# A change to a kernel

A Trainium2 kernel in Tile for eight cores. Each change is traced through the code before it is run; then its result is given, and at the end why.

## The inputs

From the reference program:

~~~python
D_MODEL = 1024
BATCH = 1
SEQ = 512
DEPTH = 2
GRID_W = 64
CTX_LEN = 256
HEAD_DIM = 64
N_HEADS_A = 8
N_KV_A = 2
N_HEADS_B = 8
N_HEADS_C = 8
N_KV_C = 2
MIX_WIDTH = HEAD_DIM * (N_HEADS_A + N_HEADS_B + N_HEADS_C)
Q_BLOCK = 128
NB_ROWS = 8
NB_COLS = 16
WINDOW = 128
ROPE_THETA = 10000.0
EPS = 1e-6
IN_SIZES = (
    N_HEADS_A * HEAD_DIM, N_KV_A * HEAD_DIM, N_KV_A * HEAD_DIM,
    N_HEADS_B * HEAD_DIM, N_HEADS_B * HEAD_DIM, N_HEADS_B * HEAD_DIM,
    N_HEADS_C * HEAD_DIM, N_KV_C * HEAD_DIM, N_KV_C * HEAD_DIM,
    MIX_WIDTH,
)
IN_WIDTH = sum(IN_SIZES)
kernel_name = "hybrid_parallel_groups_flow_backbone"
_drawn_inputs = setup_float32
def setup_float32(seed: int = 0) -> dict:
    key = jax.random.key(0)
    ks = jax.random.split(key, 14)
    f32 = jnp.float32
    n_rel = (2 * NB_ROWS - 1, 2 * NB_COLS - 1)
    return {
        "x": jax.random.normal(ks[0], (BATCH, SEQ, D_MODEL), f32),
        "c": jax.random.normal(ks[1], (BATCH, D_MODEL), f32),
        "ctx": jax.random.normal(ks[2], (BATCH, CTX_LEN, D_MODEL), f32),
        "c_ctx": jax.random.normal(ks[3], (D_MODEL,), f32),
        "norm_w": 1.0 + 0.05 * jax.random.normal(ks[4], (DEPTH, D_MODEL), f32),
        "ada_w": jax.random.normal(ks[5], (DEPTH, D_MODEL, 3 * D_MODEL), f32) * D_MODEL ** -0.5,
        "ada_b": 0.02 * jax.random.normal(ks[6], (DEPTH, 3 * D_MODEL), f32),
        "w_in": jax.random.normal(ks[7], (DEPTH, D_MODEL, IN_WIDTH), f32) * D_MODEL ** -0.5,
        "w_out": jax.random.normal(ks[8], (DEPTH, MIX_WIDTH, D_MODEL), f32) * MIX_WIDTH ** -0.5,
        "q_norm_a": 1.0 + 0.05 * jax.random.normal(ks[9], (DEPTH, HEAD_DIM), f32),
        "k_norm_a": 1.0 + 0.05 * jax.random.normal(ks[10], (DEPTH, HEAD_DIM), f32),
        "rpb_b": 0.1 * jax.random.normal(ks[11], (DEPTH, N_HEADS_B) + n_rel, f32),
        "sink_c": 0.5 * jax.random.normal(ks[12], (DEPTH, N_HEADS_C), f32),
        "final_norm_w": 1.0 + 0.05 * jax.random.normal(ks[13], (D_MODEL,), f32),
    }
def setup_float32(seed=0):
    import zlib
    import numpy as np
    out = dict(_drawn_inputs(seed))
    spreads = {}
    factors = {'norm_w': 2.723,
     'ada_b': 2.702,
     'q_norm_a': 8.0,
     'k_norm_a': 8.0,
     'rpb_b': 8.0,
     'sink_c': 64.0}
    for name, (base, spread) in spreads.items():
        noise = np.random.default_rng([zlib.crc32(name.encode()), seed]).standard_normal(out[name].shape)
        drawn = base * np.exp(spread * noise) if base else spread * noise
        out[name] = __import__('jax').numpy.asarray(drawn.astype(out[name].dtype))
    for name, factor in factors.items():
        out[name] = (out[name] * factor).astype(out[name].dtype)
    return out
def setup_inputs():
    return {k: jnp.asarray(v).astype(jnp.bfloat16) for k, v in setup_float32(0).items()}
~~~

## The kernel

This version passes the check below. Parts that the changes do not touch are left out, as marked.

~~~python
import numpy as np
from concourse import mybir
import concourse.bass as bass
A = mybir.AluOpType
F = mybir.ActivationFunctionType
X = mybir.AxisListType.X
bf = mybir.dt.bfloat16
f16 = mybir.dt.float16
f32 = mybir.dt.float32
CORES = ("core_a", "core_b", "hbm")
G8 = [list(range(8))]
NEG = -1.0e30
def input_shard_spec():
    return {
# ... lines 15 to 17 left out
        "ada_b": (None, CORES),
# ... lines 19 to 21 left out
def _consts():
# ... lines 23 to 27 left out
    win = np.full((64, 64), NEG, np.float32)
# ... lines 29 to 32 left out
    mt = np.tile(win.T, (2, 1))
# ... lines 34 to 39 left out
    S = np.concatenate([-sin, sin], 1).reshape(4, 128, 64).transpose(1, 0, 2)
# ... lines 41 to 45 left out
class Buf:
    def __init__(self, tag, bufs, make):
        self.tag, self.bufs, self.make, self.t = tag, bufs, make, None
    def __call__(self):
        if self.t is None:
            self.t = self.make()
        return self.t
def _buf(key):
    k = key[0] if isinstance(key, tuple) else key
    return k if isinstance(k, Buf) else None
class Plan:
    LAT = 200.0
    SAME = {"PE": 0.0, "DVE": 130.0, "ACT": 190.0, "POOL": 100.0, "X": 0.0}
    def __init__(self):
        self.tasks = []
        self.fills = set()
    def add(self, eng, dur, fn, r=(), w=(), at=0.0, fill=False):
        if fill:
            self.fills.add(len(self.tasks))
        self.tasks.append((eng, float(dur), fn, tuple(r), tuple(w), float(at)))
    def run(self):
        n = len(self.tasks)
        deps = [set() for _ in range(n)]
        wr, rd = {}, {}
        for i, (eng, dur, fn, r, w, at) in enumerate(self.tasks):
            for k in r:
                deps[i] |= set(wr.get(k, ())[-1:])
                rd.setdefault(k, []).append(i)
            for k in w:
                deps[i] |= set(wr.get(k, ())[-1:]) | set(rd.get(k, ()))
                wr.setdefault(k, []).append(i)
                rd[k] = []
            deps[i].discard(i)
        succ = [[] for _ in range(n)]
        for i in range(n):
            for d in deps[i]:
                succ[d].append(i)
        def lat(a, b):
            ea, eb = self.tasks[a][0], self.tasks[b][0]
            return self.SAME[ea] if ea == eb else (0.0 if "X" in (ea, eb) else self.LAT)
        prio = [0.0] * n
        for i in reversed(range(n)):
            prio[i] = self.tasks[i][1] + max((lat(i, j) + prio[j] for j in succ[i]), default=0.0)
        users = {}
        bufs = [set() for _ in range(n)]
        for i, t in enumerate(self.tasks):
            for k in t[3] + t[4]:
                b = _buf(k)
                if b is not None:
                    bufs[i].add(b)
                    users.setdefault(b, []).append(i)
        for b in users:
            users[b] = sorted(set(users[b]))
        done, start = {}, {}
        free = {}
# ... lines 101 to 107 stand in the diff
                    if len(q) >= b.bufs:
                        old = q[-b.bufs]
                        if any(u not in done for u in users[old]):
                            return None
                        t = max([t] + [done[u] + (self.LAT if self.tasks[u][0] != self.tasks[i][0] else 0.0) for u in users[old]])
            return t
        alloc = set()
# ... lines 115 to 121 stand in the diff
                    continue
                eng = self.tasks[i][0]
                st = e if eng == "X" else max(e, free.get(eng, 0.0))
                seen.append((st, i))
                key = (st, -prio[i], i)
                if best is None or key < best[0]:
                    best = (key, i, st)
            assert best is not None, "no task can start"
            _, i, st = best
            eng, dur = self.tasks[i][0:2]
            if eng != "X":
                st0, lim = st, st + min(0.6 * dur, 250.0)
                for st2, j in seen:
                    if self.tasks[j][0] == eng and st2 < lim and prio[j] - (st2 - st0) > prio[i] - (st - st0):
                        i, st = j, st2
            left.discard(i)
            start[i], done[i] = st, st + self.tasks[i][1]
            free[self.tasks[i][0]] = done[i]
            for b in bufs[i]:
                if b not in alloc:
                    alloc.add(b)
                    order.setdefault(b.tag, []).append(b)
        for i in sorted(self.fills):
            eng, dur = self.tasks[i][0:2]
# ... lines 146 to 155 stand in the diff
        return max(done.values())
def kernel(tc, ins, outs):
    nc = tc.nc
    eye, small_np, cs_np = _consts()
    d_eye = nc.inline_tensor(eye, name="c_eye")
    d_small = nc.inline_tensor(small_np.astype(mybir.dt.np(bf)), name="c_small")
    d_cs = nc.inline_tensor(cs_np, name="c_cs")
    pools = []
    def pool(**kw):
        p = tc.sbuf_pool(**kw)
        pools.append(p)
# ... lines 167 to 169 left out
    pp = tc.psum_pool(name="ps", bufs=1)
    ps = pp.__enter__()
    def bank(tag, name, dt=f32, shape=None):
        return ps.tile(shape or [128, 512], dt, name=name, tag=tag, bufs=2)
    def one(name="one", dt=f32, shape=None):
        return bank("one", name, dt, shape)
    V, S, P, T, D = nc.vector, nc.scalar, nc.gpsimd, nc.tensor, nc.sync
    def after(inst, dep):
        tc.add_manual_dep(inst.ins, dep.ins.name, mybir.DependencyInfo(mybir.DependencyClass.Sync, mybir.DependencyReason.DATA), reason="order")
    dum = cst.tile([1, 2], f32, name="dum")
# ... lines 180 to 200 stand in the diff
    pid = D.partition_id()
    W = [cst.tile([128, 8, 768], bf, name=f"W{l}", tag=f"w{l}") for l in range(2)]
    kv = pid // 4
    def load_w(l, part):
        src = ins["w_in"][l].rearrange("(c p) n -> p c n", p=128)
        r64, g64 = pid * 64, kv * 64
        offs = [r64, r64 + 2304, r64 + 768, g64 + 512, g64 + 2816, r64 + 1280,
# ... lines 208 to 214 stand in the diff
    smallc = cst.tile([128, 512], bf, name="smallc")
    anti, mq, mtr = smallc[:, 0:128], smallc[:, 128:192], smallc[:, 192:256]
    tri = smallc[:, 256:512].rearrange("p (a b) -> p a b", a=2)
# ... lines 218 to 223 stand in the diff
    def loads_after_hx(dep):
        ds = [D.dma_start(out=smallc[:], in_=d_small[:])]
        ds += load_bias(0)
        ds += load_w(0, range(6, 12))
        ds.append(D.dma_start(out=snk[:], in_=ins["sink_c"][:, :].rearrange("l o -> o l").broadcast_to([128, 2])))
# ... lines 229 to 235 stand in the diff
            after(d, dep)
    HB = [[cst.tile([128, 14, 64], bf, name=f"HB{l}{q}", tag=("hb1" if q else f"hb0{l}")) for q in range(2)] for l in range(1)]
    BT = [cst.tile([128, 14, 64], bf, name=f"BT{l}") for l in range(2)]
    def load_bias(l):
        ds = []
        if l == 1:
            HB.append([cst.tile([128, 14, 64], bf, name=f"HB{l}{q}", tag=("hb1" if q else f"hb0{l}")) for q in range(2)])
        for q in range(2):
            for h in range(2):
# ... lines 245 to 247 left out
                ds.append(D.dma_start(out=HB[l][q][64 * h:64 * h + 64, :, :], in_=src))
        return ds
    def mask_q(l):
        P.tensor_tensor(HB[l][0][:], HB[l][0][:], mq.unsqueeze(1).broadcast_to([128, 14, 64]), A.add)
    def mask_t(l):
        P.tensor_tensor(BT[l][:], HB[l][1][:, ::-1, ::-1], mtr.unsqueeze(1).broadcast_to([128, 14, 64]), A.add)
    WO = [cst.tile([128, 3, 4, 1024], bf, name=f"WO{l}", tag=f"wo{l}") for l in range(2)]
    def load_wo(l):
        w = ins["w_out"][l]
        return [D.dma_start(out=WO[l][:, i], in_=w[512 * i:512 * i + 512, :].rearrange("(p d) n -> p d n", p=128)) for i in (1, 0, 2)]
    mhalf = cst.tile([128, 4], f32, name="mhalf")
    P.memset(mhalf[:], -0.5)
    onesb = cst.tile([128, 128], bf, name="onesb")
    P.memset(onesb[:], 1.0)
    epsc = cst.tile([128, 1], f32, name="epsc")
    P.memset(epsc[:], 1e-6)
# ... lines 264 to 270 stand in the diff
    idb = cst.tile([128, 128], bf, name="idb")
    idh = cst.tile([128, 128], f16, name="idh")
    nbT = cst.tile([128, 22], f32, name="nbT")
    modall = [cst.tile([128, 8, 3, 2], f32, name=f"modall{l}") for l in range(2)]
    sx = [cst.tile([128, 8, 2], f32, name=f"sx{l}") for l in range(2)]
    def mod_mm(l, pm):
        for j in range(3):
            for c in range(8):
                T.matmul(pm[:, 4 * j:4 * j + 4], lhsT=ada[l][:, c, 128 * j:128 * j + 128], rhs=ch[:, c, :], start=(c == 0), stop=(c == 7))
    def mod_sum(l, pm, m1, m2):
        pmv = pm[:, 0:12].rearrange("p (j e v) -> p j e v", j=3, e=2)
        V.tensor_tensor(m1[:], pmv[:, :, 0, :], nbT[:, 16 + 3 * l:19 + 3 * l].unsqueeze(2).broadcast_to([128, 3, 2]), A.add)
        return V.tensor_tensor(m2[:], pmv[:, :, 1, :], m1[:], A.add)
    def mod_scale(l):
        ma = modall[l][:].rearrange("p r j v -> p (r j) v")
        return V.scalar_tensor_tensor(sx[l][:], ma[:, 8:16, :], 1.0, nbT[:, 8 * l:8 * l + 8].unsqueeze(2).broadcast_to([128, 8, 2]), A.add, A.mult)
# ... lines 287 to 289 left out
    def rope_a(l):
        for q in range(2):
            P.tensor_tensor(CW[:, :, q, 0, :], cs[:, 0], wq32[:, l, q, :].unsqueeze(1).broadcast_to([128, 4, 64]), A.mult)
            for hf in range(2):
                a, b = 32 * hf, 32 - 32 * hf
                P.tensor_tensor(SW[:, :, q, 0, a:a + 32], cs[:, 1, :, a:a + 32], wq32[:, l, q, b:b + 32].unsqueeze(1).broadcast_to([128, 4, 32]), A.mult)
    XT = cst.tile([128, 8, 96], f32, name="XT")
    hTx = cst.tile([128, 8, 64], f16, name="hTx")
    hTc = cst.tile([128, 8, 32], f16, name="hTc")
# ... lines 299 to 307 left out
    RU = [cst.tile([128, 4, 96], f16, name=f"RU{h}") for h in range(3)]
# ... lines 309 to 319 left out
    def bc(ap, shape):
        return ap.broadcast_to(shape)
    def psum(tag, dt=f32, shape=None):
        return Buf(tag, 2, lambda: bank(tag, tag, dt, shape))
    def sbuf(tag, bufs, shape, dt):
        return Buf(tag, bufs, lambda: wrk.tile(shape, dt, name=tag, tag=tag, bufs=bufs))
    cx, xx = slice(64, 96), slice(0, 64)
    def h4(hf):
        return slice(4 * hf, 4 * hf + 4)
    def table(add, func, r, w):
        add("ACT", 1400, lambda: S.activation(dum[:, 0:1], dum[:, 1:2], func), r, w)
    def inv_rms(add, v, r):
        sl = (xx, cx)[v]
        n = sl.stop - sl.start
        pr = psum("one")
# ... lines 335 to 350 stand in the diff
        add("DVE", 85, lambda: V.scalar_tensor_tensor(cf[:], sg[:], 1.0, cc2[:], A.add, A.mult), ["sg", "cc2"], ["cf"])
        add("DVE", 77, lambda: V.tensor_scalar(cf2[:], cf[:], 0.5, 0.0, A.mult, A.add), ["cf"], ["cf2"])
        add("DVE", 77, lambda: V.tensor_copy(ch[:, :, 0:2].rearrange("p c v -> p v c"), cf2[:]), ["cf2"], ["ch0"])
        add("DVE", 85, lambda: V.tensor_tensor(ch[:, :, 2:4].rearrange("p c v -> p v c"), cf2[:], ch[:, :, 0:2].rearrange("p c v -> p v c"), A.subtract), ["ch0"], ["ch"])
        add("DVE", 135, lambda: V.tensor_copy(idb[:], idf[:]), ["idf"], ["idb"])
        pt = psum("one", bf, [128, 1024])
        add("PE", 20, lambda: T.transpose(pt()[:, 0:22], nb[0:22, :], idb[0:22, 0:22]), ["nb", "idb"], [pt])
        add("DVE", 88, lambda: V.tensor_copy(nbT[:], pt()[:, 0:22]), [pt], ["nbT"])
        pm = psum("one")
        m1, m2 = wrk.tile([128, 3, 2], f32, name="m1", bufs=1), cst.tile([128, 3, 2], f32, name="m2_0")
        add("PE", 620, lambda: mod_mm(0, pm()), ["ada", "ch"], [pm])
# ... lines 362 to 365 left out
        add("POOL", 60, send_mod, ["m2"], ["tm"])
        add("X", 3400, None, ["tm"], ["modall"])
        add("DVE", 85, lambda: mod_scale(0), ["modall"], ["sx"])
        px = [psum("st", bf, [128, 4, 96]) for _ in range(2)]
        for hf in range(2):
            def tr(hf=hf):
                for c in range(4):
                    T.transpose(px[hf]()[:, c, :], xl[:, 512 * hf + 128 * c:512 * hf + 128 * c + 128], idb[0:96, 0:96])
            add("PE", 330, tr, ["xl", "idb"], [px[hf]])
            add("ACT", 412, lambda hf=hf: S.activation(sqt[:, h4(hf), :], px[hf]()[:], F.Square, scale=1.0 / 32), [px[hf]], [("sq", hf)])
            add("DVE", 465, lambda hf=hf: V.tensor_copy(XT[:, h4(hf), :], px[hf]()[:]), [px[hf]], [("X", hf), (px[hf], "e")])
        for v in (1, 0):
            inv_rms(add, v, [("sq", 0), ("sq", 1)])
        ma = modall[0][:].rearrange("p r j v -> p (r j) v")
        tmp = sbuf("scr", 3, [128, 8, 96], f32)
        tmp2 = sbuf("scr", 3, [128, 8, 96], f32)
        xs = [("X", 0), ("X", 1)]
        add("DVE", 332, lambda: V.tensor_tensor(tmp()[:, :, cx], XT[:, :, cx], bc(rsb[:, cx].unsqueeze(1), [128, 8, 32]), A.mult), xs + [("rs", 1)], [(tmp, 1)])
        add("DVE", 602, lambda: V.tensor_tensor(tmp()[:, :, xx], XT[:, :, xx], bc(rsb[:, xx].unsqueeze(1), [128, 8, 64]), A.mult), xs + [("rs", 0)], [(tmp, 0)])
        add("DVE", 332, lambda: V.tensor_tensor(tmp2()[:, :, cx], tmp()[:, :, cx], bc(sx[0][:, :, 1:2], [128, 8, 32]), A.mult), [(tmp, 1), "sx"], [(tmp2, 1)])
        add("DVE", 335, lambda: V.tensor_tensor(hTc[:], tmp2()[:, :, cx], bc(ma[:, 0:8, 1:2], [128, 8, 32]), A.add), [(tmp2, 1)], ["hTc"])
        for c in range(8):
            if c < 4:
                add("ACT", 333, lambda c=c: S.activation(hTx[:, c, :], tmp()[:, c, xx], F.Identity, bias=ma[:, c, 0:1], scale=sx[0][:, c, 0:1]), [(tmp, 0), "sx"], [("hTx", c)])
            else:
                add("DVE", 223, lambda c=c: V.tensor_scalar(hTx[:, c, :], tmp()[:, c, xx], sx[0][:, c, 0:1], ma[:, c, 0:1], A.mult, A.add), [(tmp, 0), "sx"], [("hTx", c)])
# ... lines 392 to 394 left out
        hx = [("hTx", c) for c in range(8)]
        add("POOL", 60, lambda: send(1, HC, hTc), ["hTc"], ["HC"])
        add("POOL", 60, lambda: send(2, HX, hTx), hx + ["HC"], ["HX"])
        add("X", 4500, None, ["HC"], ["end"])
        add("X", 1500, None, ["HX"], ["end2"])
        table(add, F.Exp, [("sd", 0), ("sd", 1)] + hx[0:4], ["exp"])
        g = ["HX", "cs", "wqk"]
        add("POOL", 336, lambda: P.tensor_copy(wq32[:], wqk[:]), g, ["wq32"])
        add("POOL", 336, lambda: P.tensor_copy(CW[:, :, 0, 1, :], cs[:, 0]), g, ["CWc"])
        add("POOL", 336, lambda: P.tensor_copy(CW[:, :, 1, 1, :], CW[:, :, 0, 1, :]), g + ["CWc"], ["CWd"])
# ... lines 405 to 411 stand in the diff
        add = pl.add
        full = l == 0
        w = 96 if full else 64
        hx, vgw, late = (3200, 8500, 12000) if full else (3200, 0, 0)
        qk, sbs = {}, {}
        def project(t, p, a, cb=None):
            first = None
            for c in range(8):
                m = T.matmul(p()[:, 0:384], lhsT=ht(t, c), rhs=W[l][:, c, a:a + 384], start=(c == 0), stop=(c == 7))
                first = first or m
            if cb:
                cb(first)
# ... lines 424 to 439 left out
        def qk_post(j, nq):
# ... lines 441 to 447 left out
            add("ACT", 180 + 64 * nq, lambda: S.activation(sq()[:, :, q0:2, :], sb()[:, :, q0:2, 0, :], F.Square, scale=0.125), both, [sq])
            def red():
                V.tensor_reduce(ss()[:, :, q0:2], sq()[:, :, q0:2, :], axis=X, op=A.add)
                V.tensor_scalar(ss()[:, :, q0:2], ss()[:, :, q0:2], 1e-6, 0.0, A.add, A.add)
            add("DVE", 270 + 133 * nq, red, [sq], [ss])
            add("POOL", 300 + 330 * nq, lambda: P.tensor_tensor(rs()[:, :, q0:2], ss()[:, :, q0:2], mhalf[:, 0:2 * nq].rearrange("p (t q) -> p t q", t=2), A.pow), [ss], [rs])
            if t0 < 4:
                m2 = sbuf("rm2", 2, [128, 2, 2, 2, 64], f32)
                def swap():
                    for hf in range(2):
                        a, b = 32 * hf, 32 - 32 * hf
                        P.tensor_tensor(m2()[:].rearrange("p t q h d -> p (t q h) d")[:, :, a:a + 32],
                                        sb()[:].rearrange("p t q h d -> p (t q h) d")[:, :, b:b + 32],
                                        SW[:, t0:t0 + 2].rearrange("p t q h d -> p (t q h) d")[:, :, a:a + 32], A.mult)
                add("POOL", 1362, swap, both + ["SW"], [m2])
                add("DVE", 602, lambda: V.tensor_tensor(m1()[:].rearrange("p t q h d -> p (t q h d)"), sb()[:].rearrange("p t q h d -> p (t q h d)"),
                                                        CW[:, t0:t0 + 2].rearrange("p t q h d -> p (t q h d)"), A.mult), both + ["CW"], [m1])
                add("DVE", 335, lambda: V.tensor_tensor(m1()[:, :, :, 0, :], m1()[:, :, :, 0, :], m2()[:, :, :, 0, :], A.add), [m2], [m1])
                add("POOL", 680, lambda: P.tensor_tensor(q()[:, :, 1, :, :], m1()[:, :, :, 1, :], m2()[:, :, :, 1, :], A.add), [m1, m2], [(q, "C", 0), (q, "C", 1)])
            else:
                add("POOL", 350 * nq, lambda: P.tensor_tensor(m1()[:, :, q0:2, 0, :], sb()[:, :, q0:2, 0, :], bc(wq32[:, l, q0:2, :].unsqueeze(1), [128, 2, nq, 64]), A.mult), both, [m1])
            add("DVE", 70 + 133 * nq, lambda: V.tensor_tensor(q()[:, :, 0, q0:2, :], m1()[:, :, q0:2, 0, :], bc(rs()[:, :, q0:2].unsqueeze(3), [128, 2, nq, 64]), A.mult), [m1, rs], [(q, "A")])
        def qk_tr(j, nq, hs):
            t0, q = 2 * j, qk[j]
            n = len(hs)
            ptq = psum("one", f16, [128, n, 256])
            tk = slice(256 * j, 256 * j + 256)
# ... lines 475 to 488 left out
                    add("DVE", 198, lambda: V.tensor_scalar(QT[0:64, h0:h1, tk], ptq()[0:64, :, :], 0.125, 0.0, A.mult, A.add), [ptq], kq + [(ptq, "e")])
# ... lines 490 to 502 left out
            add("DVE", 270, lambda: V.scalar_tensor_tensor(gt[:, pos(t)[0], pos(t)[1], :], th()[:], 1.0, p()[:, 192:384], A.add, A.mult), [p, th], [("gt", t), (p, "e")])
# ... lines 504 to 507 left out
        def s_ctx(h, t):
            s = psum("s", f32, [128, 2, 256])
            def mm():
                for i in range(2):
                    T.matmul(s()[:, i, :], lhsT=QT[:, h, 128 * (t + i):128 * (t + i) + 128], rhs=KT[:, h, 512:768], start=True, stop=True)
            add("PE", 240, mm, [("QR", h), ("QT", h, t // 2), ("KT", h, 2)], [s])
            add("DVE", 598, lambda: V.tensor_reduce(mc[l][h][:, t:t + 2], s()[:], axis=X, op=A.max, negate=True), [s], [("mc", h, t)])
        def s_pass(h, t):
# ... lines 516 to 518 left out
            def mm():
                q = QT[:, h, 128 * t:128 * t + 128]
                T.matmul(s()[:, 0:n], lhsT=q, rhs=KT[:, h, 128 * lo:128 * hi], start=True, stop=(h == 0))
                if h == 1:
                    if t > 0:
                        T.matmul(s()[:, 0:128], lhsT=idb[:], rhs=tri[:, 0, :], start=False, stop=(t == 3))
                    if t < 3:
                        T.matmul(s()[:, n - 128:n], lhsT=idb[:], rhs=tri[:, 1, :], start=False, stop=True)
                if h == 2:
                    o = (6 - 2 * t) * 64
                    T.matmul(s()[:, 0:512], lhsT=anti, rhs=HB[l][0][:].rearrange("p d c -> p (d c)")[:, o:o + 512], start=False, stop=True)
            add("PE", (240, 260, 460)[h], mm, [("QR", h), ("QT", h, t // 2)] + all_k(h) + (["biasq"] if h == 2 else []), [s])
            add("DVE", 65 + 1.04 * n, lambda: V.tensor_reduce(mt[l][h][:, t:t + 1], s()[:, 0:n], axis=X, op=A.max, negate=True), [s], [("mt", h, t)])
        def rows(h, t0, n, key):
            pr = psum("one")
            def mm():
                for i in range(n):
                    T.matmul(pr()[0:65, 128 * i:128 * i + 128], lhsT=Mz[h][:, t0 + i, :], rhs=idh[:], start=True, stop=True)
# ... lines 537 to 541 left out
                add("DVE", 130, lambda: V.scalar_tensor_tensor(Mz[1][:, 0:4, 64], mt[l][1][:, 0:4], nsnk[:, l:l + 1], mc[l][1][:], A.min, A.min), r + ["snk"], [("Mz", h, 0)])
            else:
                add("DVE", 130, lambda: V.tensor_tensor(Mz[h][:, 0:4, 64], mt[l][h][:, 0:4], mc[l][h][:], A.min), r, [("Mz", h, 0)])
            rows(h, 0, 4, ("QR", h))
        def st_pass(h, k, PT):
# ... lines 547 to 550 left out
            def mm():
                T.matmul(s()[:, 0:n], lhsT=KT[:, h, 128 * k:128 * k + 128], rhs=QT[:, h, 128 * lo:128 * hi], start=True, stop=not masked)
                if masked and h == 2:
                    o = (6 - 2 * k) * 64
                    T.matmul(s()[:, 0:512], lhsT=idb[:], rhs=BTf[l][:, o:o + 512], start=False, stop=True)
                elif masked:
                    if k > 0:
                        T.matmul(s()[:, 0:128], lhsT=idb[:], rhs=tri[:, 0, :], start=False, stop=(k == 3))
                    if k < 3:
                        T.matmul(s()[:, n - 128:n], lhsT=idb[:], rhs=tri[:, 1, :], start=False, stop=True)
# ... lines 561 to 563 left out
        nb = nt // 2
        def normalise(h, y):
            rec = sbuf("rec", 3, [128, 2, 3], f32)
            yg = sbuf("yg", 2, [128, 2, 3, 64], f32)
            if h == 1:
# ... lines 569 to 573 left out
                add("DVE", 75, lambda: V.scalar_tensor_tensor(dn()[:, :, 0:nb], es()[:, :, 0:nb], 2.0, y()[:, :, :, 64], A.mult, A.add), [y, (es, 0), (es, 1)], [dn])
                add("DVE", 100, lambda: V.reciprocal(rec()[:, :, 0:nb], dn()[:, :, 0:nb]), [dn], [rec])
            else:
                add("DVE", 100, lambda: V.reciprocal(rec()[:, :, 0:nb], y()[:, :, :, 64]), [y], [rec])
            add("DVE", 65 + 67 * nt, lambda: V.tensor_tensor(yg()[:, :, 0:nb, :], y()[:, :, :, 0:64], gt[:, :, 0:nb, 64 * h:64 * h + 64], A.mult), [y] + [("gt", t) for t in range(nt)], [yg])
            for a in range(2):
                add("DVE", 65 + 67 * nb, lambda a=a: V.tensor_tensor(U16[:, a, 0:nb, h, :], yg()[:, a, 0:nb, :], bc(rec()[:, a, 0:nb].unsqueeze(2), [128, nb, 64]), A.mult), [yg, rec], [("U", h, a)])
        def weigh(h, PT, y):
            def mm():
                for t in range(4):
                    ks = [k for k in range(6) if h != 1 or k > 3 or abs(k - t) <= 1]
                    for i, k in enumerate(ks):
                        T.matmul(y()[:, pos(t)[0], pos(t)[1], :], lhsT=PT()[:, k, 128 * t:128 * t + 128], rhs=V1[l][:, k, h, :], start=(i == 0), stop=(i == len(ks) - 1))
            add("PE", 560 if h == 1 else 800, mm, [(PT, k) for k in range(6)] + [("V", t) for t in range(6)], [y])
        def ctx_scores(h, PC):
            s = psum("s", f32, [128, 2, 256])
            def mm1():
                for t in range(2):
                    T.matmul(s()[:, t, :], lhsT=QT[:, h, 512 + 128 * t:640 + 128 * t], rhs=KT[:, h, 512:768], start=True, stop=True)
            def mx():
                if h == 1:
                    V.tensor_reduce(mt[0][1][:, 4:6], s()[:], axis=X, op=A.max, negate=True)
                    V.tensor_scalar(Mz[1][:, 4:6, 64], mt[0][1][:, 4:6], nsnk[:, 0:1], 0.0, A.min, A.add)
                else:
                    V.tensor_reduce(Mz[h][:, 4:6, 64], s()[:], axis=X, op=A.max, negate=True)
            add("PE", 240, mm1, [("QRc", h), ("QT", h, 2), ("KT", h, 2)], [s])
            add("DVE", 860 if h == 1 else 598, mx, [s] + (["snk"] if h == 1 else []), [("Mz", h, 4)])
            rows(h, 4, 2, ("QRc", h))
            s2 = psum("st", f32, [128, 2, 256])
            def mm2():
                for i in range(2):
                    T.matmul(s2()[:, i, :], lhsT=KT[:, h, 512 + 128 * i:640 + 128 * i], rhs=QT[:, h, 512:768], start=True, stop=True)
            add("PE", 240, mm2, [("QRc", h), ("QT", h, 2), ("KT", h, 2)], [s2])
            add("ACT", 478, lambda: S.activation(PC()[:], s2()[:], F.Exp), [s2], [PC])
        def ctx_weigh(h, PC, y):
            def mm3():
                for t in range(2):
                    for i in range(2):
                        T.matmul(y()[:, t, 2, :], lhsT=PC()[:, i, 128 * t:128 * t + 128], rhs=V1[0][:, 4 + i, h, :], start=(i == 0), stop=(i == 1))
            add("PE", 140, mm3, [PC, ("V", 4), ("V", 5)], [y])
        def send_u(h):
            for k in range(2):
                pu = psum("s", f16, [64, 4, 96])
                def tr(k=k, pu=pu):
                    for t in ((0, 1, 4) if full else (0, 1)):
                        o = pu()[:, 2 * t:2 * t + 2, 0:64] if t < 4 else pu()[:, :, 64:96]
                        T.transpose(o, U16[:, k, min(t, 2), h, :], idh[:])
                add("PE", 200 if full else 140, tr, [("U", h, k)], [pu])
# ... lines 622 to 624 left out
                    add("DVE", 65 + 2.1 * w, lambda pu=pu: V.tensor_copy(SU[h][:, 4:8, 0:w], pu()[:, :, 0:w]), [pu], [("SU", h, 1)])
            def send():
                cc.remote_dma_broadcast_einops(RU[h][:, :, 0:w], SU[h][:, :, 0:w], remote_sem=cc.sems[h], rearrange="R (a b) S f -> S (R a) b f", sizes={"a": 16, "b": 4})
                cc.wait_inc(cc.sems[h], 16, acquire=[RU[h][:]])
            add("POOL", 60, send, [("SU", h, 0), ("SU", h, 1)], [("TU", h)])
            add("X", 1300, None, [("TU", h)], [("RU", h)])
        po = [psum("pp", f32, [128, 4, 96] if full else None) for _ in range(2)]
        def out_mm(h, hf, start, stop):
            i = (0, 2, 1)[h]
            def mm():
                if full:
                    for c in range(4):
                        n = 512 * hf + 128 * c
                        for d in range(4):
                            T.matmul(po[hf]()[:, c, :], lhsT=WO[0][:, i, d, n:n + 128], rhs=RU[h][:, d, :], start=(start and c == 0 and d == 0), stop=(stop and c == 3 and d == 3))
# ... lines 640 to 646 stand in the diff
        add("X", 0, None, [], [("ht", t) for t in range(4)], at=hx)
        add("X", 0, None, [], ["wvg"], at=vgw)
        for t in (4, 5, 0, 1, 2, 3):
            p = psum("pp")
            nq = 2 if full or t < 4 else 1
            add("PE", 1500 if t > 3 else 1300, lambda t=t, p=p, nq=nq: project(t, p, 0 if nq == 2 else 192, on_first if t == 4 else None), [("ht", t)], [p])
            qk_evac(t, p, nq)
            if nq == 1:
                v_post(t, p, 192)
        for j in (2, 0, 1):
            qk_tr(j, 2 if full or j < 2 else 1, (2,))
        if full:
            add("X", 0, None, [], ["hb0"], at=6500)
            add("POOL", 1650, lambda: mask_q(0), ["hb0"], ["biasq"])
            add("POOL", 1650, lambda: mask_t(0), ["hb0"], ["biast"])
        for j in (2, 0, 1):
            qk_post(j, 2 if full or j < 2 else 1)
            qk_tr(j, 2 if full or j < 2 else 1, (0, 1))
        for t in ((4, 5, 0, 1, 2, 3) if full else (0, 1, 2, 3)):
            vg(t)
        if full:
            def sinks():
                V.tensor_scalar(nsnk[:], snk[:], -1.0, 0.0, A.mult, A.add)
                V.tensor_copy(sinkf[:], snk[:])
            add("X", 0, None, [], ["snk0"], at=late)
            add("DVE", 130, sinks, ["snk0"], ["snk"])
        heads = (2, 0, 1)
        for h in heads:
# ... lines 675 to 682 left out
            y = psum("one", f32, [128, 2, nb, 65])
            PC = sbuf("PC", 1, [128, 2, 256], f16)
            if full:
# ... lines 686 to 691 left out
        if full:
            pm = psum("one")
            m1, m2 = wrk.tile([128, 3, 2], f32, name="m1", bufs=1), cst.tile([128, 3, 2], f32, name="m2_1")
            add("X", 0, None, [], ["ada1"], at=16000)
            add("PE", 750, lambda: mod_mm(1, pm()), ["ada1"], [pm])
            add("DVE", 300, lambda: mod_sum(1, pm(), m1, m2), [pm], ["m2"])
            def send_mod():
                cc.remote_dma_broadcast_einops(modall[1][:], m2[:], remote_sem=cc.sems[3], repeat="R p j v -> S p R j v")
                cc.wait_inc(cc.sems[3], 16, acquire=[modall[1][:]])
# ... lines 701 to 707 stand in the diff
            def gate_row():
# ... lines 709 to 719 stand in the diff
                P.tensor_copy(gb()[:, :, xx], bc(ma[:, 16:24, 0:1], [128, 8, 64]))
                P.tensor_copy(gb()[:, :, cx], bc(ma[:, 16:24, 1:2], [128, 8, 32]))
            add("POOL", 890, gate_cols, [], [gb], at=16000)
        else:
# ... lines 724 to 729 stand in the diff
                        T.matmul(po[hf]()[0:64, 128 * c:128 * c + 128], lhsT=res[k][:, 4 * hf + c, :], rhs=idb[:], start=(c == 0 and k == 0), stop=False)
            for hf in range(2):
                add("PE", 450, lambda hf=hf: residual(hf), ["r0", "r1"] + [("V", t) for t in range(4)] + [("gt", t) for t in range(4)], [po[hf]])
        add("X", 0, None, [], ["wo"], at=20000 if full else 16000)
        for h in heads[0:2]:
            for hf in range(2):
                out_mm(h, hf, h == heads[0], False)
        for hf in range(2):
            out_mm(heads[2], hf, False, True)
        if full:
            table(add, F.Sqrt, last + [("SU", 1, 0)], ["sqrt"])
            ma = modall[1][:].rearrange("p r j v -> p (r j) v")
            tmp = sbuf("scr", 3, [128, 8, 96], f32)
            tmp2 = sbuf("scr", 3, [128, 8, 96], f32)
            for v, sl in ((1, cx), (0, xx)):
                wd = sl.stop - sl.start
                for hf in range(2):
                    add("DVE", 65 + 4.2 * wd, lambda hf=hf, sl=sl: V.tensor_tensor(tmp2()[:, h4(hf), sl], po[hf]()[:, :, sl], gb()[:, h4(hf), sl], A.mult), [po[hf], gb], [(tmp2, v, hf)])
                parts = [slice(0, 8)] if v else [h4(0), h4(1)]
                for k, c in enumerate(parts):
                    n = c.stop - c.start
                    src = [(tmp2, v, 0), (tmp2, v, 1)] if v else [(tmp2, v, k)]
                    add("DVE", 65 + 1.04 * n * wd, lambda c=c, sl=sl: V.tensor_tensor(XT[:, c, sl], tmp2()[:, c, sl], XT[:, c, sl], A.add), src, [("X", v, k)])
                    add("ACT", 95 + 0.83 * n * wd, lambda c=c, sl=sl: S.activation(sqt[:, c, sl], XT[:, c, sl], F.Square, scale=1.0 / 32), [("X", v, k)], [("sq", v, k)])
                inv_rms(add, v, [("sq", v, k) for k in range(len(parts))])
            add("DVE", 332, lambda: V.tensor_tensor(tmp()[:, :, cx], XT[:, :, cx], bc(sx[1][:, :, 1:2], [128, 8, 32]), A.mult), [("X", 1, 0), "sx1"], [(tmp, 1)])
            add("DVE", 332, lambda: V.tensor_tensor(tmp()[:, :, cx], tmp()[:, :, cx], bc(rsb[:, cx].unsqueeze(1), [128, 8, 32]), A.mult), [("rs", 1)], [(tmp, 1)])
            add("DVE", 335, lambda: V.tensor_tensor(hTc[:], tmp()[:, :, cx], bc(ma[:, 0:8, 1:2], [128, 8, 32]), A.add), [(tmp, 1)], ["hTc"])
# ... lines 758 to 770 stand in the diff
            ns = [slice(512 * hf, 512 * hf + 512) for hf in range(2)]
            fz = [sbuf("scr", 3, [64, 512], f32) for _ in range(2)]
            for hf in range(2):
                add("ACT", 615, lambda hf=hf: S.activation(sqt[0:64].rearrange("p c t -> p (c t)")[:, 0:512], po[hf]()[0:64, :], F.Square, scale=1.0 / 32, accum_out=ssx[:, hf:hf + 1]), [po[hf]], [("ss", hf), (po[hf], "s")])
                add("DVE", 602, lambda hf=hf: V.tensor_tensor(fz[hf]()[:], po[hf]()[0:64, :], fw[:, ns[hf]], A.mult), [po[hf], (po[hf], "s")], [fz[hf]])
            add("DVE", 130, lambda: V.tensor_scalar(ssx[:, 2:3], ssx[:, 0:1], ssx[:, 1:2], 1e-6, A.add, A.add), [("ss", 0), ("ss", 1)], ["ms"])
            add("POOL", 505, lambda: P.tensor_tensor(ssx[:, 3:4], ssx[:, 2:3], mhalf[0:64, 0:1], A.pow), ["ms"], ["rs"])
            add("ACT", 520, lambda: S.activation(fin[:, 0:512], fz[0]()[:], F.Copy, scale=ssx[:, 3:4]), [fz[0], "rs"], ["f0"])
            add("DVE", 396, lambda: V.tensor_scalar(fin[:, 512:1024], fz[1]()[:], ssx[:, 3:4], 0.0, A.mult, A.add), [fz[1], "rs"], ["f1"])
        return pl
    def exchange_h():
        with tc.collective(replica_groups=G8, shared_outs=[HX[:], HC[:]], sems=2) as cc:
            r1, r2 = cc.sems
            cc.remote_dma_broadcast_einops(HC[:], hTc[:], remote_sem=r1, repeat="R p c t -> S p c R t")
            cc.remote_dma_broadcast_einops(HX[:], hTx[:], remote_sem=r2, repeat="R p c t -> S p c R t")
            cc.wait_inc(r1, 16, acquire=[HC[:]])
            cc.wait_inc(r2, 16, acquire=[HX[:]])
    P.memset(KT[64:65, :, :], 1.0)
    for l in range(2):
        P.memset(V1[l][:, :, :, 64:65], 2.0)
    d_gate = nc.dram_tensor("d_gate", [1024], f32)
    gbc = cst.tile([128, 1024], f32, name="gbc")
    WOg = WO[1][:].bitcast(f16)
# ... lines 794 to 799 stand in the diff
        with tc.collective(replica_groups=G8, shared_outs=[modall[0][:], HC[:], HX[:]], sems=3) as cc:
            start_plan(cc).run()
        for l in range(2):
            with tc.collective(replica_groups=G8, shared_outs=[RU[h][:] for h in range(3)] + ([modall[1][:]] if l == 0 else []), sems=4 - l) as cc:
                layer_plan(l, cc, loads_layer1 if l else loads_after_hx).run()
            if l == 0:
                exchange_h()
    allf = [cst.tile([64, 8, 512], bf, name=f"allf{hf}", tag=("wo0", "w0")[hf]) for hf in range(2)]
    with tc.collective(replica_groups=G8, shared_outs=[a[:] for a in allf], sems=2) as cc:
        for hf in range(2):
            cc.remote_dma_broadcast_einops(allf[hf][:], fin[:, 512 * hf:512 * hf + 512], remote_sem=cc.sems[hf], repeat="R p f -> S p R f")
        for hf in range(2):
            cc.wait_inc(cc.sems[hf], 16, acquire=[allf[hf][:]])
    for hf in range(2):
        n = slice(512 * hf, 512 * hf + 512)
        D.dma_start(out=outs[0][0].rearrange("(r t) n -> t r n", r=8)[:, :, n], in_=allf[hf][:])
    pp.__exit__(None, None, None)
    for p in reversed(pools):
        p.__exit__(None, None, None)
~~~

## The check

Each version is built for the chip and then run in the instruction-level simulator with its race detector on. The run must end, and the outputs must be finite and agree with the reference within bounds. A version can fail by a data race, a semaphore race, a deadlock, NaN or inf, wrong values, a read of memory that it has not written, or a refusal by the build. The simulator fills memory that was never written with NaN and refuses most reads of bytes that still belong to an earlier tile. Tile gives a tile its slot at its first write; tiles of one tag take their slots in the order in which the code first writes them, while other ready work may be reordered; a deadlock over slots is found when the kernel is built.

## Change 1, to the kernel above

~~~diff
--- before.py
+++ after.py
@@ -101,7 +101,7 @@
         order = {}
         left = set(range(n)) - self.fills
         def earliest(i):
-            t = max([self.tasks[i][5]] + [done[d] + lat(d, i) for d in deps[i]])
+            t = max([self.tasks[i][5]] + [done[d] + lat(d, i) for d in deps[i] if d in done])
             for b in bufs[i]:
                 if b not in alloc:
                     q = order.get(b.tag, [])
@@ -115,7 +115,7 @@
         while left:
             best, seen = None, []
             for i in left:
-                if any(d not in done for d in deps[i]):
+                if any(d not in done and d not in self.fills for d in deps[i]):
                     continue
                 e = earliest(i)
                 if e is None:
@@ -146,10 +146,13 @@
             t = max([self.tasks[i][5]] + [done[d] + lat(d, i) for d in deps[i]])
             for a, b in sorted((start[j], done[j]) for j in start if self.tasks[j][0] == eng):
                 if b > t:
-                    if a >= t + dur + 100.0:
+                    if a >= t + dur + (100.0 if eng == "POOL" else 0.0):
                         break
                     t = b
             start[i], done[i] = t, t + dur
+            print("FILL", i, eng, dur, round(t), [round(start[j]) for j in succ[i]])
+        for j in sorted(range(n), key=lambda i: (start[i], i)):
+            if self.tasks[j][0]=="PE" and j not in self.fills: print("PE", j, round(start[j]), round(done[j]), self.tasks[j][4][:1])
         for i in sorted(range(n), key=lambda i: (start[i], i)):
             if self.tasks[i][2] is not None:
                 self.tasks[i][2]()
@@ -180,21 +183,21 @@
     V.memset(dum[:], 1.0)
     cc2 = cst.tile([128, 2, 8], bf, name="cc2")
     S.dma_start(out=cc2[:, 0, :], in_=ins["c"][0].rearrange("(p c) -> p c", p=128))
-    S.dma_start(out=cc2[:, 1, :], in_=ins["c_ctx"][:].rearrange("(p c) -> p c", p=128))
+    D.dma_start(out=cc2[:, 1, :], in_=ins["c_ctx"][:].rearrange("(p c) -> p c", p=128))
     ada = [cst.tile([128, 8, 384], bf, name="ada0", tag="ada")]
     D.dma_start(out=ada[0][:], in_=ins["ada_w"][0].rearrange("(p c) n -> p c n", p=128))
     idf = cst.tile([128, 128], f32, name="idf")
     S.dma_start(out=idf[:], in_=d_eye[:])
+    S.activation(dum[:, 0:1], dum[:, 1:2], F.Tanh)
     nb = cst.tile([28, 128], bf, name="nb")
-    S.dma_start(out=nb[0:16, :], in_=ins["norm_w"][:, :].rearrange("l (c p) -> (l c) p", p=128))
-    S.dma_start(out=nb[16:22, :], in_=ins["ada_b"][:, :].rearrange("l (j p) -> (l j) p", p=128))
-    S.activation(dum[:, 0:1], dum[:, 1:2], F.Tanh)
+    D.dma_start(out=nb[0:16, :], in_=ins["norm_w"][:, :].rearrange("l (c p) -> (l c) p", p=128))
+    D.dma_start(out=nb[16:22, :], in_=ins["ada_b"][:, :].rearrange("l (j p) -> (l j) p", p=128))
     xl = cst.tile([96, 1024], bf, name="xl", tag="xl")
     D.dma_start(out=xl[0:64, :], in_=ins["x"][0])
     D.dma_start(out=xl[64:96, :], in_=ins["ctx"][0])
     wqk = cst.tile([128, 2, 2, 64], bf, name="wqk")
-    D.dma_start(out=wqk[:, :, 0, :], in_=ins["q_norm_a"][:, :].rearrange("(o l) d -> o l d", o=1).broadcast_to([128, 2, 64]))
-    D.dma_start(out=wqk[:, :, 1, :], in_=ins["k_norm_a"][:, :].rearrange("(o l) d -> o l d", o=1).broadcast_to([128, 2, 64]))
+    for i, k in enumerate(("q_norm_a", "k_norm_a")):
+        P.dma_start(out=wqk[:, :, i, :], in_=ins[k][:, :].rearrange("(o l) d -> o l d", o=1).broadcast_to([128, 2, 64]))
     cs = cst.tile([128, 2, 4, 64], f32, name="cs")
     stg = cst.tile([1, 2, 592], bf, name="stg")
     V.memset(stg[:], 0.0)
@@ -208,7 +211,6 @@
                 g64 + 640, g64 + 2944, r64 + 1792, r64 + 3072, r64 + 4096, r64 + 3584]
         return [D.dma_start(out=W[l][:, :, 64 * i:64 * i + 64], in_=src[:, :, bass.ds(offs[i], 64)]) for i in part]
     load_w(0, range(2))
-    D.dma_start(out=cs[:].rearrange("p a b c -> p (a b c)"), in_=d_cs[:])
     for l in range(2):
         D.dma_start(out=stg[0:1, l, 48:513], in_=ins["rpb_b"][l, 0].rearrange("(o d) j -> o (d j)", o=1))
     d_stg = nc.dram_tensor("d_stg", [2, 592], bf)
@@ -218,6 +220,7 @@
     snk = cst.tile([128, 2], bf, name="snk")
     def loads_after_mod(dep):
         ds = load_w(0, range(2, 6))
+        ds.append(D.dma_start(out=cs[:].rearrange("p a b c -> p (a b c)"), in_=d_cs[:]))
         ds.append(D.dma_start(out=d_stg[:, :].rearrange("(o l) j -> o l j", o=1), in_=stg[:]))
         for d in ds:
             after(d, dep)
@@ -229,7 +232,6 @@
         ada.append(cst.tile([128, 8, 384], bf, name="ada1", tag="ada"))
         ds.append(D.dma_start(out=ada[1][:], in_=ins["ada_w"][1].rearrange("(p c) n -> p c n", p=128)))
         ds += load_wo(0)
-        ds += load_wo(1)
         ds += load_bias(1)
         ds += load_w(1, range(12))
         for d in ds:
@@ -264,7 +266,6 @@
     KT = cst.tile([128, 3, 768], f16, name="KT")
     QT = cst.tile([128, 3, 768], f16, name="QT")
     V.memset(KT[64:128], 0.0)
-    V.memset(QT[64:128], 0.0)
     Mz = [cst.tile([128, 6, 65], f16, name=f"Mz{h}") for h in range(3)]
     V1 = [cst.tile([128, 6, 3, 65], f16, name=f"V1{l}") for l in range(2)]
     ch = cst.tile([128, 8, 4], f16, name="ch")
@@ -335,16 +336,22 @@
         def mm():
             for c in range(8):
                 T.matmul(pr()[:, 0:n], lhsT=onesb[:], rhs=sqt[:, c, sl], start=(c == 0), stop=(c == 7))
-        add("PE", 300, mm, r, [pr])
+        add("PE", 300, mm, r, [pr, ("pr", v)])
         add("ACT", 145 + 0.83 * n, lambda: S.activation(sd[:, sl], pr()[:, 0:n], F.Sqrt, bias=epsc[:]), [pr, "sqrt"], [("sd", v)])
         add("DVE", 65 + 6.3 * n, lambda: V.reciprocal(rsb[:, sl], sd[:, sl]), [("sd", v)], [("rs", v)])
+    def warm(add, n, r):
+        pw = psum("pp")
+        def mm():
+            for _ in range(n):
+                T.matmul(pw()[:], lhsT=onesb[:], rhs=W[0][:, 0, 0:512], start=True, stop=True)
+        add("PE", 430 * n, mm, r, [pw])
     def start_plan(cc):
         pl = Plan()
         add = pl.add
         sg = cst.tile([128, 2, 8], f32, name="sg")
         cf = cst.tile([128, 2, 8], f32, name="cf")
         cf2 = cst.tile([128, 2, 8], f32, name="cf2")
-        for k, t in (("cc2", 2600), ("idf", 3000), ("ada", 4500), ("nb", 3500), ("xl", 5300), ("wqk", 5600), ("cs", 9700)):
+        for k, t in (("cc2", 2300), ("idf", 5000), ("ada", 4900), ("nb", 5000), ("xl", 5400), ("wqk", 6600), ("cs", 11000)):
             add("X", 0, None, [], [k], at=t)
         add("ACT", 110, lambda: S.activation(sg[:], cc2[:], F.Tanh, scale=0.5), ["cc2"], ["sg"])
         table(add, F.Sqrt, ["sg"], ["sqrt"])
@@ -405,7 +412,9 @@
         add("POOL", 680, lambda: [P.tensor_copy(SW[:, :, q, 1, :], cs[:, 1]) for q in range(2)], g, ["SWc"])
         add("POOL", 3000, lambda: rope_a(0), ["wq32"] + g, ["CWa"])
         add("POOL", 1000, lambda: [P.memset(m[:], 0.0) for m in Mz], g, ["Mz"])
-        add("DVE", 135, lambda: V.tensor_copy(idh[:], idf[:]), ["idf", "hTc"], ["idh"])
+        add("DVE", 135, lambda: V.tensor_copy(idh[:], idf[:]), ["idf"] + hx, ["idh"])
+        add("DVE", 1207, lambda: V.memset(QT[64:128], 0.0), hx, ["qz"])
+        warm(add, 10, [("pr", 0)])
         return pl
     def layer_plan(l, cc, on_first):
         pl = Plan()
@@ -640,7 +649,7 @@
                 else:
                     for d in range(4):
                         T.matmul(po[hf]()[0:64, :], lhsT=RU[h][:, d, 0:64], rhs=WOg[:, i, d, 512 * hf:512 * hf + 512], start=False, stop=(stop and d == 3))
-            add("PE", 700 if full else 880, mm, [("RU", h), "wo"], [po[hf]])
+            add("PE", 700 if full else 880, mm, [("RU", h), "wo"] + ([] if full else [("wg", i, hf, d, q) for d in range(4) for q in range(2)]), [po[hf]])
         if not full:
             add("POOL", 1400, lambda: P.memset(QT[64:65, :, 0:512], 0.0), [], [("QR", h) for h in range(3)])
         add("X", 0, None, [], [("ht", 4), ("ht", 5)])
@@ -701,7 +710,7 @@
             add("POOL", 60, send_mod, ["m2"], ["tm"])
             add("X", 1700, None, ["tm"], ["modall1"])
             add("DVE", 85, lambda: mod_scale(1), ["modall1"], ["sx1"])
-            add("X", 0, None, [], ["hb1"], at=45000)
+            add("X", 0, None, [], ["hb1"], at=28000)
             add("POOL", 1650, lambda: mask_q(1), ["hb1"], ["biasq1"], fill=True)
             add("POOL", 1650, lambda: mask_t(1), ["hb1"], ["biast1"], fill=True)
             add("POOL", 3000, lambda: rope_a(1), [], ["CW", "SW"], at=20000)
@@ -709,11 +718,6 @@
                 D.dma_start(out=d_gate[:].rearrange("(c p) -> p c", p=128), in_=modall[1][:].rearrange("p r j v -> p (r j) v")[:, 16:24, 0])
                 D.dma_start(out=gbc[:], in_=d_gate[:].rearrange("(o n) -> o n", o=1).broadcast_to([128, 1024]))
             add("X", 5000, gate_row, ["modall1"], ["gbc"])
-            for j, i in enumerate((1, 0, 2)):
-                for hf in range(2):
-                    for d in range(4):
-                        n = slice(512 * hf, 512 * hf + 512)
-                        add("POOL", 1150, lambda i=i, d=d, n=n: P.tensor_tensor(WOg[:, i, d, n], WO[1][:, i, d, n], gbc[:, n], A.mult), ["gbc"], [], at=31000 + 6000 * j, fill=True)
             gb = sbuf("scr", 3, [128, 8, 96], f32)
             def gate_cols():
                 ma = modall[0][:].rearrange("p r j v -> p (r j) v")
@@ -724,6 +728,13 @@
             res = [cst.tile([128, 8, 64], bf, name=f"res{i}") for i in range(2)]
             add("POOL", 520, lambda: P.tensor_copy(res[0][:], XT[:, :, xx]), [], ["r0"], at=17000)
             add("POOL", 1000, lambda: P.tensor_tensor(res[1][:], XT[:, :, xx], res[0][:], A.subtract), ["r0"], ["r1"])
+            for j, i in enumerate((1, 0, 2)):
+                for hf in range(2):
+                    for d in range(4):
+                        for q in range(2 if j == 2 else 1):
+                            n = slice(512 * hf, 512 * hf + 512) if j < 2 else slice(512 * hf + 256 * q, 512 * hf + 256 * q + 256)
+                            eng, e = ((P, "POOL"), (V, "DVE"))[j == 2]
+                            add(e, 1150 if e == "POOL" else 332, lambda i=i, d=d, n=n, eng=eng: eng.tensor_tensor(WOg[:, i, d, n], WO[1][:, i, d, n], gbc[:, n], A.mult), ["r1"] if j < 2 else [], [("wg", i, hf, d, q)], at=9000 + 4000 * j, fill=True)
             def residual(hf):
                 for c in range(4):
                     for k in range(2):
@@ -758,13 +769,16 @@
             add("X", 6500, None, ["hTc"], ["end"])
             for hf in range(2):
                 add("DVE", 331, lambda hf=hf: V.tensor_tensor(tmp()[:, h4(hf), xx], XT[:, h4(hf), xx], bc(rsb[:, xx].unsqueeze(1), [128, 4, 64]), A.mult), [("rs", 0), ("X", 0, hf)], [(tmp, 0, hf)])
-            for c in (0, 4, 1, 5, 2, 6, 3, 7):
+            for c in (0, 4, 3, 7, 1, 5, 2, 6):
                 r = [(tmp, 0, c // 4), "sx1"]
-                if c < 4:
+                if c in (3, 7):
+                    add("POOL", 300, lambda c=c: P.tensor_scalar(hTx[:, c, :], tmp()[:, c, xx], sx[1][:, c, 0:1], ma[:, c, 0:1], A.mult, A.add), r, [("hTx", c)])
+                elif c < 4:
                     add("ACT", 333, lambda c=c: S.activation(hTx[:, c, :], tmp()[:, c, xx], F.Identity, bias=ma[:, c, 0:1], scale=sx[1][:, c, 0:1]), r, [("hTx", c)])
                 else:
                     add("DVE", 223, lambda c=c: V.tensor_scalar(hTx[:, c, :], tmp()[:, c, xx], sx[1][:, c, 0:1], ma[:, c, 0:1], A.mult, A.add), r, [("hTx", c)])
             hx_ = [("hTx", c) for c in range(8)]
+            warm(add, 7, [("pr", 0), "hTc"])
             add("X", 3000, None, hx_, ["end2"])
             table(add, F.Exp, [("sd", 0), ("sd", 1)] + hx_, ["exp"])
         else:
@@ -794,6 +808,8 @@
     fin = cst.tile([64, 1024], bf, name="fin")
     fw = cst.tile([64, 1024], bf, name="fw", tag="xl")
     def loads_layer1(first):
+        for d in load_wo(1):
+            after(d, first)
         after(D.dma_start(out=fw[:], in_=ins["final_norm_w"][:].rearrange("(o n) -> o n", o=1).broadcast_to([64, 1024])), first)
     E = mybir.EngineType
     with tc.manual_schedule(engines={E.PE, E.Activation, E.DVE, E.Pool}):
~~~

### Trace

1. The diff, in order.
- `earliest` and the ready test ignore predecessors that are in `fills`. The gap margin is 100 only on POOL. Two prints are added.
- Opening loads: `c_ctx` and `nb` move to the sync queue, and `wqk` moves to gpsimd. The Tanh moves earlier. The `cs` load moves into `loads_after_mod`.
- `load_wo(1)` leaves `loads_after_hx` for `loads_layer1`.
- The `QT[64:128]` memset becomes a DVE task, and `idh` waits for `hx`.
- `inv_rms` also writes key `("pr", v)`. `warm` is new: PSUM tag `pp`, operands `onesb` and `W[0][:, 0, 0:512]`.
- The start `at` times change. `warm(add, 10, ...)` goes into `start_plan`, and `warm(add, 7, ...)` goes into the end of layer 0.
- `out_mm` of layer 1 gains `("wg", ...)` reads. The `WOg` scaling moves from layer 0 to layer 1 as fills, with 16 on POOL and 16 half-size ones on DVE.
- `hTx` chunks 3 and 7 go to POOL in layer 0's ending.

2. The opening loads. Each tile keeps its name and its bytes: `cc2[:, 1, :]`, `nb[0:16]`, `nb[16:22]`, `wqk[:, :, i, :]`. The gpsimd DMA is plain and needs no transpose, so a software queue may carry it. Tile orders the reads behind the loads, whatever the plan's guessed times are. The PE transpose reads `nb[0:22, :]`, and rows 0 to 21 are all written. Nothing is found here.

3. `cs`. Its readers in the start plan are POOL tasks with `g = ["HX", "cs", "wqk"]`. The new loader is `loads_after_mod`, whose call site is in left-out lines. By its name and its `after(d, dep)` it belongs to the modulation step, ahead of HX. The deciding call is not printed, so nothing is charged to it.

4. QT's memset. Is any of rows 64:128 read before it? The printed QT uses are in `layer_plan`, which runs after `start_plan(cc).run()` has issued every start task. `QT[0:64, ...]` is written in `qk_tr` there. The memset comes first in program order, and that closes it.

5. `warm` in `start_plan`. The call passes `n=10` and `r=[("pr", 0)]`. On each of the ten trips, first, middle and last alike, the operand is `W[0][:, 0, 0:512]`, 512 columns of chunk 0. The output is `pw()[:]`, [128, 512] f32, which is 2048 bytes and exactly one bank, so the shape is legal. `onesb` is memset before the plans. The question is who wrote W[0] columns 0 to 511 before this point.

6. The writers of W[0]. `load_w` puts part i at columns `64 * i:64 * i + 64`.
- `load_w(0, range(2))` at the top writes columns 0 to 127.
- `loads_after_mod` has `load_w(0, range(2, 6))`, which writes columns 128 to 383.
- `loads_after_hx` has `ds += load_w(0, range(6, 12))`, which writes columns 384 to 767.

Columns 384 to 511 are parts 6 and 7, so only `loads_after_hx` writes them.

7. When does `loads_after_hx` run? It is passed as `layer_plan(l, cc, loads_layer1 if l else loads_after_hx)` and is called from `project` as `cb(first)` when `t == 4`. That lies in layer 0's plan, which is run after the `with` block holding `start_plan(cc).run()`. Moreover `after(d, dep)` holds those loads behind layer 0's first projection matmul. The PE issues the warm matmuls before that matmul, and the Trainium skill's TensorE page says MATMULs start and complete in program order. All ten warm matmuls therefore read columns 384 to 511 while they are still unwritten. Tile cannot supply an order, because the write is issued after the read and becomes a WAR instead.

8. Could an earlier write cover those bytes? W[0] is made with its own tag, `w0`, and one buffer. Its only other printed user is `allf`, at the very end. No memset of W appears. The bytes hold the simulator's NaN, and the matmul reads them as its operand for columns 384 to 511 of `pw`. `pw` itself is never read, and the next `pp` user, `project`, starts with `start=(c == 0)`. The garbage therefore need not reach the outputs, but the read of unwritten memory happens on every schedule.

9. The second `warm`, at layer 0's end. Parts 0 to 11 of W[0] have all been issued by then, so the same slice is fully written. The task's key `("pr", 0)` is produced in layer 0 by `inv_rms(add, 0, ...)`. It is clean.

10. WO[1]. `load_wo(1)` is issued after layer 1's first projection matmul, and the fills are issued later in layer 1. Is each fill issued before its `out_mm`? The planner now ignores fills when it dates `out_mm`, so only luck of the times keeps the order. POOL fills need "r1": r0 starts at 17000 or later, so r1 ends near 18500. Then 16 fills of 1150 take 18400, reaching about 37000. `out_mm` of heads 2 and 0 are dated by RU and "wo" at 16000. If RU[0] is planned before about 36000, that matmul is issued ahead of its last scaling and reads raw bf16 bits as f16, giving wrong values. The full timetable depends on left-out tasks, so this stays a strong suspicion.

11. The remaining places. The POOL `tensor_scalar` for `hTx[:, 3]` and `hTx[:, 7]` has SBUF operands only: `tmp`, `sx[1]`, `ma`. GpSimd may therefore do it. In the DVE `WOg` multiply, both SBUF inputs start at partition 0. `gbc` is filled in layer 0 by `gate_row` before layer 1 begins. The prints are harmless.

12. Weighing. The read of `W[0][:, 0, 384:512]` in the start plan is certain, independent of timing, and comes early in the run. The fill order of step 10 is only possible, and it comes in layer 1. The forecast is that the run fails first on a read of memory never written. It might be reported as NaN on the way, since the fill value is NaN.

Verdict before the run: it reads memory that it has not written, or goes out of bounds (chance of passing: 8 in 100).

### Result

The version read memory that it had not written, or went out of bounds.

~~~text
concourse.bass_interp.WorkerFailure: Worker process crashed during simulation: 1 (exit code 1), 2 (exit code 1), 3 (exit code 1), 4 (exit code 1), 5 (exit code 1), 6 (exit code 1), 7 (exit code 1), 8 (exit code 1)
Worker 1 raised RuntimeError: Attempt to read data for sbuf tensor W0_127 (id: 15) accessed memory that's partially uninitialized
(The other workers' errors are in this exception's `raised`, and on stderr.)
~~~

## Trying a fix

Steps 5 to 8 found it: `W0_127` (id 15), worker 1, is `W[0]`, columns 384 to 511 unwritten at `warm`. `sqt` is wholly written before `("pr", 0)` and offers 512 columns. Step 10's likely kindred slip, `out_mm` issued ahead of a fill, is closed by issuing predecessors first.

~~~diff
--- before.py
+++ after.py
@@ -154,7 +154,15 @@
         for j in sorted(range(n), key=lambda i: (start[i], i)):
             if self.tasks[j][0]=="PE" and j not in self.fills: print("PE", j, round(start[j]), round(done[j]), self.tasks[j][4][:1])
-        for i in sorted(range(n), key=lambda i: (start[i], i)):
+        gone = set()
+        def issue(i):
+            if i in gone:
+                return
+            gone.add(i)
+            for d in sorted(deps[i]):
+                issue(d)
             if self.tasks[i][2] is not None:
                 self.tasks[i][2]()
+        for i in sorted(range(n), key=lambda i: (start[i], i)):
+            issue(i)
         return max(done.values())
 def kernel(tc, ins, outs):
@@ -344,5 +352,5 @@
         def mm():
             for _ in range(n):
-                T.matmul(pw()[:], lhsT=onesb[:], rhs=W[0][:, 0, 0:512], start=True, stop=True)
+                T.matmul(pw()[:], lhsT=onesb[:], rhs=sqt[:].rearrange("p c t -> p (c t)")[:, 0:512], start=True, stop=True)
         add("PE", 430 * n, mm, r, [pw])
     def start_plan(cc):
~~~

Both squares in the start plan write all 8 chunks of `sqt` before the `inv_rms` matmuls, so 512 of its 768 columns are defined; layer 0 only rewrites them. The output remains one bank. Issuing predecessors first moves nothing except late fills, whose own inputs come earlier, so no cycle appears. The remaining risk is a fault hidden in left-out lines, the moved loads or the tight PSUM tag `pp`. A pass is more likely than not. Chance of passing: 77 in 100.

The patched version passed the check.

The run confirms that `warm` was the uninitialized reader; on a chip the patched version was not run. The `sqt` read cures the fault and keeps all the warm-up matmuls, their width and the later loads. The recursive `issue` was not tested alone, and nothing printed shows that any fill came late. Issuing parts 6 and 7 of `load_w` before `start_plan` would have covered columns 384 to 511. Whether columns 128 to 383 are loaded ahead of the start plan's `warm` rests on the left-out call of `loads_after_mod`, so nothing printed shows that this alone would have been enough.

## Why change 1 failed

The rule is the check's own: a plain matmul's read of memory that no write has filled is refused, even if its result is thrown away. Before the change no printed matmul of the start plan read `W[0]`; the first printed reader was `project`, in layer 0's plan. On its own, in straight code like this, Tile makes a read wait only for writes issued ahead of it.

A chip makes no such check, and the stale bytes should reach no output: `pw` is never read, and `project` opens with `start=(c == 0)`, which by the Trainium skill's PSUM page overwrites.

On a chip. Only the checker objects to this; by the code and the pages no harm to the result on a chip follows (not run).

The trace in hindsight. The forecast of the failure was right. Steps 6 and 7 decided it and hold. Steps 3 and 10 rested in part on left-out lines, and both said so. The failing run did not settle step 10's doubt about the order of the `WOg` fills: it stopped on the earlier read. Nor does the pass show whether a fill would have come late, because in the patched version `issue` runs a task's predecessors first and so closes that case whatever the planned times are.

To carry over. When a dummy or warm-up matmul borrows a tile that is loaded in parts, list which load writes each column it reads and check that all of them are issued before it, even if its result is thrown away.
